# A change to a kernel

A Trainium2 kernel in Tile for eight cores. Each change is traced through the code before it is run; then its result is given, and at the end why.

## The inputs

From the reference program:

~~~python
D_MODEL = 1024
BATCH = 1
SEQ = 2048
DEPTH = 1
GRID_W = 64
CTX_LEN = 256
ROPE_THETA = 10000.0
Q_BLOCK = 128
EPS = 1e-6
MLA_HEADS = 6
MLA_NOPE = 64
MLA_ROPE = 32
MLA_V = 64
MLA_Q_RANK = 256
MLA_KV_RANK = 128
GQA_HEADS = 6
GQA_KV_HEADS = 2
GQA_HEAD_DIM = 64
CONV_WIDTH = 256
D_FF = 4 * D_MODEL
MLA_OUT = MLA_HEADS * MLA_V
GQA_OUT = GQA_HEADS * GQA_HEAD_DIM
MIX_WIDTH = MLA_OUT + GQA_OUT + CONV_WIDTH
GQA_KV_W = GQA_KV_HEADS * GQA_HEAD_DIM
KV_COLS = MLA_KV_RANK + MLA_ROPE + 2 * GQA_KV_W
Q_COLS = MLA_Q_RANK + GQA_HEADS * GQA_HEAD_DIM
IN_COLS = KV_COLS + Q_COLS + 3 * CONV_WIDTH
ALPHA = (2.0 * DEPTH) ** 0.25
BETA = (8.0 * DEPTH) ** -0.25
N_MOD = 6
kernel_name = "hybrid_mla_gqa_shortconv_dit_trunk"
_drawn_inputs = setup_float32
def setup_float32(seed: int = 0) -> dict:
    key = jax.random.key(0)
    ks = jax.random.split(key, 24)
    nrm = jax.random.normal
    f32 = jnp.float32
    d = D_MODEL
    return {
        "x": nrm(ks[0], (BATCH, SEQ, d), f32),
        "c": nrm(ks[1], (BATCH, d), f32),
        "ctx": nrm(ks[2], (BATCH, CTX_LEN, d), f32),
        "c_ctx": nrm(ks[3], (d,), f32),
        "w_ada": nrm(ks[4], (DEPTH, d, N_MOD * d), f32) * (0.5 * d ** -0.5),
        "b_ada": nrm(ks[5], (DEPTH, N_MOD * d), f32) * 0.01,
        "w_in": nrm(ks[6], (DEPTH, d, IN_COLS), f32) * d ** -0.5,
        "g_cq": 1.0 + 0.1 * nrm(ks[7], (DEPTH, MLA_Q_RANK), f32),
        "w_uq": nrm(ks[8], (DEPTH, MLA_Q_RANK, MLA_HEADS * (MLA_NOPE + MLA_ROPE)), f32) * MLA_Q_RANK ** -0.5,
        "g_ckv": 1.0 + 0.1 * nrm(ks[9], (DEPTH, MLA_KV_RANK), f32),
        "w_ukv": nrm(ks[10], (DEPTH, MLA_KV_RANK, MLA_HEADS * (MLA_NOPE + MLA_V)), f32) * MLA_KV_RANK ** -0.5,
        "g_qn": 1.0 + 0.1 * nrm(ks[11], (DEPTH, GQA_HEAD_DIM), f32),
        "g_kn": 1.0 + 0.1 * nrm(ks[12], (DEPTH, GQA_HEAD_DIM), f32),
        "w_conv": nrm(ks[13], (DEPTH, 3, CONV_WIDTH), f32) * 3.0 ** -0.5,
        "w_o": nrm(ks[14], (DEPTH, MIX_WIDTH, d), f32) * (BETA * MIX_WIDTH ** -0.5),
        "ln1_g": 1.0 + 0.1 * nrm(ks[15], (DEPTH, d), f32),
        "ln1_b": 0.02 * nrm(ks[16], (DEPTH, d), f32),
        "w_mlp1": nrm(ks[17], (DEPTH, d, D_FF), f32) * d ** -0.5,
        "w_mlp2": nrm(ks[18], (DEPTH, D_FF, d), f32) * (BETA * D_FF ** -0.5),
        "ln2_g": 1.0 + 0.1 * nrm(ks[19], (DEPTH, d), f32),
        "ln2_b": 0.02 * nrm(ks[20], (DEPTH, d), f32),
    }
def setup_float32(seed=0):
    import zlib
    import numpy as np
    out = dict(_drawn_inputs(seed))
    spreads = {}
    factors = {'ctx': 8.0,
     'c_ctx': 8.0,
     'b_ada': 6.302,
     'g_cq': 8.0,
     'w_uq': 7.373,
     'g_ckv': 8.0,
     'g_qn': 8.0,
     'g_kn': 8.0,
     'ln1_b': 2.875,
     'ln2_b': 2.957}
    for name, (base, spread) in spreads.items():
        noise = np.random.default_rng([zlib.crc32(name.encode()), seed]).standard_normal(out[name].shape)
        drawn = base * np.exp(spread * noise) if base else spread * noise
        out[name] = __import__('jax').numpy.asarray(drawn.astype(out[name].dtype))
    for name, factor in factors.items():
        out[name] = (out[name] * factor).astype(out[name].dtype)
    return out
def setup_inputs():
    return {k: jnp.asarray(v).astype(jnp.bfloat16) for k, v in setup_float32(0).items()}
~~~

## The kernel

This version passes the check below. Parts that the changes do not touch are left out, as marked.

~~~python
import numpy as np
import concourse.bass as bass
import concourse.tile as tile
from concourse import mybir
from concourse.libnrt import PhysicalAddress, get_dma_mask_from_physical, logical_to_physical_core_id
BF = mybir.dt.bfloat16
FH = mybir.dt.float16
F32 = mybir.dt.float32
ACT = mybir.ActivationFunctionType
ALU = mybir.AluOpType
AX = mybir.AxisListType
ALPHA = 2.0 ** 0.25
EPS = 1e-6
ET = mybir.EngineType
S = 2048
RG = [list(range(8))]
def input_shard_spec():
    ax = ("core_a", "core_b", "hbm")
    return {
        "x": (None, ax, None),
        "ctx": (None, ax, None),
        "c": (None, ax),
        "c_ctx": (ax,),
        "w_ada": (None, ax, None),
    }
def _tables():
    pos = np.arange(S)
    row, col = pos // 64, pos % 64
    def cs(dim):
        nf = dim // 4
        inv = 10000.0 ** (-np.arange(nf, dtype=np.float64) / nf)
        ang = np.concatenate([row[:, None] * inv, col[:, None] * inv], axis=-1)
        cos = np.repeat(np.cos(ang), 2, axis=1).T
        sin = np.repeat(np.sin(ang), 2, axis=1).T.copy()
        sin[0::2] *= -1.0
        return cos, sin
    c64, s64 = cs(64)
    c32, s32 = cs(32)
    g = np.stack([np.tile(c64, (2, 1)), np.tile(s64, (2, 1))], axis=1)
    m = np.stack([np.tile(c32, (4, 1)), np.tile(s32, (4, 1))], axis=1)
    return g.astype(np.float16), m.astype(np.float16)
def kernel(tc: tile.TileContext, ins: dict, outs: list) -> None:
# ... lines 43 to 58 left out
    with ExitStack() as es:
        cp = es.enter_context(tc.sbuf_pool(name="const", bufs=1))
        big = es.enter_context(tc.sbuf_pool(name="big", bufs=1))
        wk = es.enter_context(tc.sbuf_pool(name="wk", bufs=2))
        ps = es.enter_context(tc.psum_pool(name="ps", bufs=1))
        def S1(shape, dt=F32, name="s1"):
            return ps.tile(shape, dt, tag="s1", bufs=2, name=name)
        def S2(shape, dt=F32, name="s2"):
            return ps.tile(shape, dt, tag="s2", bufs=3, name=name)
        def PV(shape, dt=F32, name="pv"):
            return ps.tile(shape, dt, tag="pv", bufs=1, name=name)
        M1 = cp.tile([128, 8, 32], F32, name="M1")
        M2 = cp.tile([128, 8, 32], F32, name="M2")
        KG = big.tile([128, 2, 2304], FH, tag="KG", name="KG")
        KT2 = [big.tile([128, 3, 2304], FH, tag=f"B{i + 1}", name=f"KT{i}") for i in range(2)]
        VG = big.tile([128, 8, 2, 130], FH, tag="VG", name="VG")
        VM = big.tile([128, 8, 2, 390], FH, tag="C", name="VM")
        VCGr = big.tile([32, 8, 130], FH, tag="VCGr", name="VCGr")
        VCMr = big.tile([32, 8, 390], FH, tag="VCMr", name="VCMr")
        HB = cp.tile([128, 10, 4], FH, name="HB")
        man = ExitStack()
        man.enter_context(tc.manual_schedule(engines={ET.PE, ET.Activation, ET.DVE, ET.Pool, ET.SP}))
        ccr = cp.tile([128, 2], BF, name="ccr")
        wada = big.tile([128, 6144], BF, tag="wada", name="wada")
        cstt = cp.tile([128, 3, 128], FH, name="cstt")
        ident = cstt[:, 0, :]
        swp = cstt[:, 1, :]
        xin = big.tile([128, 2, 1024], BF, tag="xin", name="xin")
        zin = big.tile([32, 1024], BF, tag="KTs", name="zin")
        winA = big.tile([128, 8, 1056], BF, tag="A1", name="winA")
        winB = big.tile([128, 8, 768], BF, tag="A2", name="winB")
        winv = ins["w_in"][0].rearrange("(j p) c -> p j c", p=128)
        prA = cp.tile([48, 128], BF, name="prA")
        prC = cp.tile([5, 128], BF, name="prC")
        prB = cp.tile([22, 128], BF, name="prB")
        rg = cp.tile([128, 2, 256], FH, name="rg")
        rm = cp.tile([128, 2, 256], FH, name="rm")
        wukv = cp.tile([128, 768], BF, name="wukv")
        wuq = cp.tile([128, 2, 576], BF, name="wuq")
# ... lines 98 to 111 left out
        warm = cp.tile([128, 512], BF, name="warm")
        nc.vector.memset(warm[:], 1.0)
        epsc = cp.tile([128, 2], F32, name="epsc")
        nc.vector.memset(epsc[:, 0:1], EPS)
        nc.vector.memset(epsc[:, 1:2], EPS / ALPHA ** 2)
        onesf = cp.tile([128, 128], BF, name="onesf")
        nc.vector.memset(onesf[:], 1.0)
        bonesf = cp.tile([128, 128], BF, name="bonesf")
# ... lines 120 to 124 left out
        CC = ccs.enter_context(tc.collective(
            replica_groups=RG,
            shared_outs=[M1[:], M2[:], KG[0:64], KT2[0][0:96], KT2[1][0:96], VG[:], VM[:], VCGr[:], VCMr[:], HB[:]], sems=8))
        def send(k, dst, src, pat):
            return CC.remote_dma_broadcast_einops(dst, src, remote_sem=CC.sems[k], repeat=pat)
        def heat(n):
            w = PV([128, 512], name="wm")
            for _ in range(n):
                nc.tensor.matmul(w[:], lhsT=warm[:, 0:128], rhs=warm[:], start=True, stop=True)
        sc = cp.tile([128, 2], F32, name="sc")
# ... lines 135 to 137 left out
        sh = cp.tile([128, 2], FH, name="sh")
# ... lines 139 to 144 left out
        ads = cp.tile([128, 32], F32, name="ads")
# ... lines 146 to 159 left out
        identb = cp.tile([128, 128], BF, name="identb")
        nc.vector.tensor_copy(identb[:], ident)
        PAD16 = 33632256.0
        KTs = big.tile([96, 6, 288], FH, tag="KTs2", name="KTs")
        KGs = big.tile([64, 2, 288], FH, tag="KGs", name="KGs")
        VGs = big.tile([128, 2, 2, 65], FH, tag="VGs", name="VGs")
        VMs = big.tile([128, 2, 6, 65], FH, tag="VMs", name="VMs")
        VCGs = big.tile([32, 2, 65], FH, tag="VCGs", name="VCGs")
        VCMs = big.tile([32, 6, 65], FH, tag="VCMs", name="VCMs")
        QT = big.tile([128, 6, 256], FH, tag="QT", name="QT")
        QG = big.tile([128, 6, 256], FH, tag="QG", name="QG")
        AM = [cp.tile([128, 2, 128], FH, name=f"AM{i}") for i in range(2)]
# ... lines 172 to 179 left out
        def pad(e, K, r0):
            e.memset(K[r0:128].rearrange("p h c -> p (h c)").bitcast(F32), PAD16)
# ... lines 182 to 193 left out
        for j in range(8):
            nc.tensor.transpose(tpc[:, j, :], zin[:, j * 128:(j + 1) * 128], identb[0:32, 0:32])
        pps = PV([128, 64], BF, name="pps")
        nc.tensor.transpose(pps[:, 0:48], prA[:], identb[0:48, 0:48])
        pT = cp.tile([128, 48], F32, name="pT")
        nc.vector.tensor_copy(pT[:], pps[:, 0:48])
        bT = pT[:, 0:48]
        nc.vector.tensor_scalar(pT[:, 8:16], pT[:, 8:16], 1.0, None, op0=ALU.add)
        heat(7)
        ppc = PV([128, 64], BF, name="ppc")
        nc.tensor.transpose(ppc[:, 0:5], prC[:], identb[0:5, 0:5])
        pC = cp.tile([128, 5], F32, name="pC")
        gqs = cp.tile([128, 3], F32, name="gqs")
        Mx = cp.tile([128, 16, 2], F32, name="Mx")
        nc.vector.tensor_reduce(Mx[:].rearrange("p t c -> p (t c)"), M1[:].rearrange("p r f -> p f r"), AX.X, ALU.add)
        nc.vector.tensor_tensor(Mx[:], Mx[:], bT[:, 0:16].unsqueeze(2).to_broadcast([128, 16, 2]), op=ALU.add)
        uT = big.tile([128, 8, 288], FH, tag="uT", name="uT")
        ct = wk.tile([128, 8, 32], F32, tag="t1", name="ct")
        JO = [0, 4, 1, 5, 2, 6, 3, 7]
        for j in JO:
            tp = tps[j // 4]
            jj = j % 4
            if j < 4:
                nc.vector.tensor_scalar(uT[:, j, 0:256], tp[:, jj, :], Mx[:, 8 + j, 0:1], Mx[:, j, 0:1], op0=ALU.mult, op1=ALU.add)
            else:
                nc.scalar.activation(uT[:, j, 0:256], tp[:, jj, :], ACT.Identity, scale=Mx[:, 8 + j, 0:1], bias=Mx[:, j, 0:1])
            if j == 0:
                nc.vector.tensor_tensor(ct[:], tpc[:], Mx[:, 8:16, 1:2].to_broadcast([128, 8, 32]), op=ALU.mult)
                nc.vector.tensor_tensor(uT[:, :, 256:288], ct[:], Mx[:, 0:8, 1:2].to_broadcast([128, 8, 32]), op=ALU.add)
        def proj(ps_ap, c0, n, rows=288):
            for k, j in enumerate(JO):
                l = winA[:, j, c0:c0 + n] if c0 < 1056 else winB[:, j, c0 - 1056:c0 - 1056 + n]
                nc.tensor.matmul(ps_ap, lhsT=l, rhs=uT[:, j, 0:rows], start=(k == 0), stop=(k == 7))
        def square(pp, rows):
            sq = wk.tile([128, rows], BF, tag="sq", bufs=3, name="sq")
            nc.scalar.activation(sq[:], pp, ACT.Square)
            return sq
        def stat(sqs, onesm, rows, mk):
            st = mk([128, rows], name="st")
            for i, sq in enumerate(sqs):
                nc.tensor.matmul(st[:], lhsT=onesm, rhs=sq[:], start=(i == 0), stop=(i == len(sqs) - 1))
            return st
        def rstd(st, n, rows):
            r = wk.tile([128, rows], F32, tag="rstd", bufs=3, name="rstd")
            nc.scalar.activation(r[:], st[:], ACT.Ln, scale=1.0 / n, bias=epsc[:, 0:1])
            nc.scalar.activation(r[:], r[:], ACT.Exp, scale=-0.5)
            return r
        nc.vector.tensor_copy(pC[:], ppc[:, 0:5])
        nc.vector.tensor_scalar(gqs[:, 0:1], pC[:, 2:3], 0.125, None, op0=ALU.mult)
# ... lines 243 to 247 left out
        def vgt(t):
            nn = 128 if t < 2 else 32
            for j in range(8):
                nc.tensor.matmul(vg[0:nn, t, :], lhsT=uT[:, j, t * 128:t * 128 + nn], rhs=winA[:, j, 288:416], start=(j == 0), stop=(j == 7))
        def sendK(k, K, Ks):
            n1 = send(k, K[:, :, 0:2048].rearrange("p h (r c) -> p h r c", r=8), Ks[:, :, 0:256], "R p h f -> S p h R f")
            n2 = send(k, K[:, :, 2048:2304].rearrange("p h (r c) -> p h r c", r=8), Ks[:, :, 256:288], "R p h f -> S p h R f")
            CC.wait_inc(CC.sems[k], n1 + n2, acquire=[K])
        def sendV(k, V, Vs, VCr, VCs):
            n1 = send(k, V[:].rearrange("p r t c -> p r (t c)"), Vs[:].rearrange("p t h c -> p (t h c)"), "R p f -> S p R f")
            n2 = send(k, VCr[:], VCs[:].rearrange("p h c -> p (h c)"), "R p f -> S p R f")
            CC.wait_inc(CC.sems[k], n1 + n2, acquire=[V[:], VCr[:]])
        VCG = big.tile([128, 2, 130], FH, tag="VCG", name="VCG")
        VCM = big.tile([128, 2, 390], FH, tag="VCM", name="VCM")
# ... lines 262 to 265 left out
        def gq_proj(jj):
            if jj == 2:
                gqp[2] = S2([128, 256], name="gq2")[:]
            proj(gqp[jj], 672 + jj * 128, 128, rows=256)
            sqq.append(square(gqp[jj], 256))
        gqn = [None] * 3
        rq_ = [None] * 3
        def gq_fin(jj, st):
            rq_[jj] = rstd(st, 64, 256)
        def gq_nrm(jj):
            gqn[jj] = wk.tile([128, 256], FH, tag="gqn", bufs=2, name="gqn")
            nc.vector.scalar_tensor_tensor(gqn[jj][:], gqp[jj], gqs[:, 0:1], rq_[jj][:], op0=ALU.mult, op1=ALU.mult)
        def gq_rope(jj):
            rq = S2([128, 256], name="rq")
            nc.tensor.matmul(rq[:], lhsT=swp, rhs=gqn[jj][:], start=True, stop=True)
            t1 = wk.tile([128, 256], F32, tag="t1", name="t1")
            t2 = wk.tile([128, 256], F32, tag="t2", name="t2")
            nc.gpsimd.tensor_tensor(t1[:], gqn[jj][:], rg[:, 0, :], op=ALU.mult)
            nc.vector.tensor_tensor(t2[:], rq[:], rg[:, 1, :], op=ALU.mult)
            for i in range(2):
                q = slice(i * 64, i * 64 + 64)
                nc.vector.tensor_tensor(QG[0:64, jj * 2 + i, :], t1[q], t2[q], op=ALU.add)
        stg = stat([sqg], bonesf[:], 288, PV)
        r_g = rstd(stg, 64, 288)
        gq_proj(0)
        gkn = wk.tile([128, 288], FH, tag="gkn", bufs=1, name="gkn")
        nc.vector.scalar_tensor_tensor(gkn[:], gk[:], pC[:, 1:2], r_g[:], op0=ALU.mult, op1=ALU.mult)
        vgt(0)
        st0 = stat([sqq[0]], bonesf[:], 256, S2)
        rot = PV([128, 256], name="rot")
        nc.tensor.matmul(rot[:], lhsT=swp, rhs=gkn[:, 0:256], start=True, stop=True)
        t1 = wk.tile([128, 256], F32, tag="t1", name="t1")
        t2 = wk.tile([128, 256], F32, tag="t2", name="t2")
        nc.vector.tensor_tensor(t1[:], gkn[:, 0:256], rg[:, 0, :], op=ALU.mult)
        for h in range(2):
            nc.scalar.copy(KGs[0:64, h, 256:288], gkn[h * 64:h * 64 + 64, 256:288])
        gq_fin(0, st0)
        gq_proj(1)
        nc.vector.tensor_tensor(t2[:], rot[:], rg[:, 1, :], op=ALU.mult)
        for h in range(2):
            q = slice(h * 64, h * 64 + 64)
            nc.vector.tensor_tensor(KGs[0:64, h, 0:256], t1[q], t2[q], op=ALU.add)
        sendK(1, KG[0:64], KGs)
        nc.vector.memset(winB[0:1, 0, 0:2], 0.0)
# ... lines 310 to 312 left out
        vgt(2)
        st1 = stat([sqq[1]], bonesf[:], 256, PV)
        nc.scalar.copy(VCGs[:, :, 0:64], vg[0:32, 2, :].rearrange("p (h c) -> p h c", h=2))
        gq_fin(1, st1)
        nc.scalar.copy(VGs[:, :, :, 0:64], vg[:, 0:2, :].rearrange("p t (h c) -> p t h c", h=2))
        gq_rope(0)
# ... lines 319 to 333 left out
        ckn = big.tile([128, 288], FH, tag="ckn", name="ckn")
        nc.scalar.copy(ckn[:], ck[:])
        pk = wk.tile([128, 288], FH, tag="pk", bufs=1, name="pk")
        kps = wk.tile([96, 288], FH, tag="kps", bufs=1, name="kps")
        kpr = wk.tile([96, 288], FH, tag="kpr", bufs=1, name="kpr")
        wuv = wukv[:].rearrange("p (h c) -> p h c", c=128)[:, :, 64:128]
        cqn = big.tile([128, 2, 256], FH, tag="cqn", name="cqn")
        X = {}
        def m_stat():
            stc = stat([sqc], onesf[:], 288, PV)
            X["rc"] = rstd(stc, 128, 288)
        def m_kp():
            kp = S2([128, 288], name="kp")
            for jj in range(2):
                for a in range(4):
                    nc.tensor.matmul(kp[32 * a:32 * a + 32, :], lhsT=winA[:, 2 * a + jj, 128:160], rhs=uT[:, 2 * a + jj, 0:288], start=(jj == 0), stop=(jj == 1))
            nc.scalar.copy(pk[:], kp[:])
        def m_ckn():
            nc.vector.scalar_tensor_tensor(ckn[:], ckn[:], pC[:, 0:1], X["rc"][:], op0=ALU.mult, op1=ALU.mult)
        def m_kpr():
            rot2 = PV([128, 256], name="rot2")
            kp2 = S2([128, 288], name="kp2")
            nc.tensor.matmul(kp2[64:96, :], lhsT=cstt[:, 2, 0:32], rhs=pk[:], start=True, stop=True)
            nc.tensor.matmul(rot2[64:96, :], lhsT=cstt[:, 2, 32:64], rhs=pk[:, 0:256], start=True, stop=True)
            nc.scalar.copy(kps[64:96], kp2[64:96, :])
            u1 = wk.tile([96, 256], F32, tag="t1", name="u1")
            u2 = wk.tile([96, 256], F32, tag="t2", name="u2")
            nc.gpsimd.tensor_tensor(u1[64:96], kps[64:96, 0:256], rm[64:96, 0, :], op=ALU.mult)
            nc.vector.tensor_tensor(u2[64:96], rot2[64:96, :], rm[64:96, 1, :], op=ALU.mult)
            nc.vector.tensor_tensor(kpr[64:96, 0:256], u1[64:96], u2[64:96], op=ALU.add)
            nc.scalar.copy(kpr[64:96, 256:288], kps[64:96, 256:288])
        def m_kn(h):
            kn = S2([128, 288], name="kn")
            for a in range(2):
                c = (h + a) * 128
                nc.tensor.matmul(kn[64 * a:64 * a + 64, :], lhsT=wukv[:, c:c + 64], rhs=ckn[:], start=True, stop=True)
            for a in range(2):
                nc.scalar.copy(KTs[0:64, h + a, :], kn[64 * a:64 * a + 64, :])
        def m_pe(i):
            nc.scalar.copy(KTs[64:96, 3 * i:3 * i + 3, :], kpr[64:96, :].unsqueeze(1).to_broadcast([32, 3, 288]))
            sendK(3 + 2 * i, KT2[i][0:96], KTs[:, 3 * i:3 * i + 3, :])
        def m_vp(t):
            nn = 128 if t < 2 else 32
            vp = S2([128, 6, 64], name="vp")
            nc.tensor.matmul(vp[0:nn], lhsT=ckn[:, t * 128:t * 128 + nn], rhs=wuv, start=True, stop=True)
            nc.scalar.copy(VMs[:, t, :, 0:64] if t < 2 else VCMs[:, :, 0:64], vp[0:nn])
        def m_v():
            sendV(4, VM, VMs, VCMr, VCMs)
            for i in range(4):
                nc.sync.dma_start(VCM[32 * i:32 * i + 32, :, :], VCMr[:].rearrange("p (t i) c -> p t i c", i=4)[:, :, i, :])
        def q_cq(i):
            cqp[i] = S2([128, 256], name="cq")[:]
            proj(cqp[i], 416 + i * 128, 128, rows=256)
            X["sq%d" % i] = square(cqp[i], 256)
            nc.scalar.copy(cqn[:, i, :], cqp[i])
        def q_stat():
            stq = stat([X["sq0"], X["sq1"]], onesf[:], 256, PV)
            X["rq"] = rstd(stq, 256, 256)
        def q_cqn():
            for i in range(2):
                nc.vector.scalar_tensor_tensor(cqn[:, i, :], cqn[:, i, :], gqs[:, 1 + i:2 + i], X["rq"][:], op0=ALU.mult, op1=ALU.mult)
        mixT = big.tile([128, 8, 256], FH, tag="mixT", name="mixT")
        prx = big.tile([128, 2, 258], FH, name="prx")
        pr = prx[:, :, 1:257]
        cbs = big.tile([128, 2, 256], FH, name="cbs")
        chs = [None, None]
        def conv_a(j):
            a = S2([128, 256], name="cva")
            proj(a[:], 1056 + j * 128, 128, rows=256)
            chs[j] = wk.tile([128, 256], FH, tag="sq", bufs=3, name="chs")
            nc.scalar.copy(chs[j][:], a[:])
        def conv_b(j):
            a = S2([128, 256], name="cvc")
            proj(a[:], 1568 + j * 128, 128, rows=256)
            nc.scalar.copy(pr[:, j, :], a[:])
            nc.gpsimd.tensor_tensor(pr[:, j, :], pr[:, j, :], chs[j][:], op=ALU.mult)
        def conv_c(j):
            b = S2([128, 256], name="cvb")
            proj(b[:], 1312 + j * 128, 128, rows=256)
            nc.scalar.copy(cbs[:, j, :], b[:])
        def halo():
            hal = cp.tile([128, 2, 2], FH, name="hal")
            nc.gpsimd.tensor_copy(hal[:, 0, :], pr[:, :, 0])
            nc.gpsimd.tensor_copy(hal[:, 1, :], pr[:, :, 255])
            n = send(7, HB[:, 1:9, :], hal[:].rearrange("p a b -> p (a b)"), "R p f -> S p R f")
            CC.wait_inc(CC.sems[7], n, acquire=[HB[:]])
        ad2 = {}
        def ada2(q):
            if q == 0:
                ad2["p"] = S2([128, 32], name="adp2")
                ad2["s"] = cp.tile([128, 32], F32, name="ads2")
            for t in range(q * 16, q * 16 + 16):
                nc.tensor.matmul(ad2["p"][:, t:t + 1], lhsT=wada[:, 2048 + t * 128:2048 + (t + 1) * 128], rhs=sh[:, 0:1], start=True, stop=True)
            if q == 1:
                nc.scalar.copy(ad2["s"][:], ad2["p"][:])
                n = send(6, M2[:], ad2["s"][:], "R p f -> S p R f")
                CC.wait_inc(CC.sems[6], n, acquire=[M2[:]])
        def mq(h):
            qp = S2([128, 256], name="qp")
            for i in range(2):
                for a in range(2):
                    c = (h + a) * 96
                    nc.tensor.matmul(qp[64 * a:64 * a + 64, :], lhsT=wuq[:, i, c:c + 64], rhs=cqn[:, i, :], start=(i == 0), stop=(i == 1))
            for a in range(2):
                nc.scalar.copy(QT[0:64, h + a, :], qp[64 * a:64 * a + 64, :])
        qr = {}
        def mq_pe(h, nh):
            qp = S2([128, 256], name="qpe")
            for i in range(2):
                for a in range(nh):
                    c = (h + a) * 96 + 64
                    nc.tensor.matmul(qp[32 * a:32 * a + 32, :], lhsT=wuq[:, i, c:c + 32], rhs=cqn[:, i, :], start=(i == 0), stop=(i == 1))
            qr[h] = wk.tile([128, 256], FH, tag="gqn", bufs=2, name="qr")
            nc.scalar.copy(qr[h][0:32 * nh], qp[0:32 * nh, :])
        def mq_rope(h, nh):
            n = 32 * nh
            rq = S2([128, 256], name="rqm")
            nc.tensor.matmul(rq[0:n, :], lhsT=swp[0:n, 0:n], rhs=qr[h][0:n, :], start=True, stop=True)
            t1 = wk.tile([128, 256], F32, tag="t1", name="t1")
            t2 = wk.tile([128, 256], F32, tag="t2", name="t2")
            nc.gpsimd.tensor_tensor(t1[0:n], qr[h][0:n, :], rm[0:n, 0, :], op=ALU.mult)
            nc.vector.tensor_tensor(t2[0:n], rq[0:n, :], rm[0:n, 1, :], op=ALU.mult)
            for a in range(nh):
                r = slice(32 * a, 32 * a + 32)
                nc.gpsimd.tensor_tensor(QT[64:96, h + a, :], t1[r], t2[r], op=ALU.add)
        W = {}
        def load(nm, tag, shape, src):
            W[nm] = big.tile(shape, BF, tag=tag, name=nm)
            nc.sync.dma_start(W[nm][:], src)
        pB = cp.tile([128, 22], F32, name="pB")
        def params2():
            pps2 = S2([128, 64], BF, name="pps2")
            nc.tensor.transpose(pps2[:, 0:22], prB[:], identb[0:22, 0:22])
            nc.scalar.copy(pB[:], pps2[:, 0:22])
        Mv = cp.tile([128, 32], F32, name="Mv")
        uA = cp.tile([128, 8], F32, name="uA")
        uB = cp.tile([128, 8], F32, name="uB")
        Mvh = cp.tile([128, 32], FH, name="Mvh")
        def mods():
            nc.gpsimd.tensor_tensor(M2[:, 0:4], M2[:, 0:4], M2[:, 4:8], op=ALU.add)
            nc.gpsimd.tensor_tensor(M2[:, 0:2], M2[:, 0:2], M2[:, 2:4], op=ALU.add)
            nc.gpsimd.tensor_tensor(Mv[:], M2[:, 0], M2[:, 1], op=ALU.add)
            nc.gpsimd.tensor_tensor(Mv[:], Mv[:], pT[:, 16:48], op=ALU.add)
            nc.gpsimd.tensor_copy(Mvh[:, 8:32], Mv[:, 8:32])
            nc.gpsimd.tensor_scalar(Mvh[:, 0:8], Mv[:, 0:8], 1.0 / ALPHA, None, op0=ALU.mult)
            t14 = cp.tile([128, 8], F32, name="t14")
            nc.gpsimd.tensor_scalar(t14[:], Mv[:, 16:24], 1.0, None, op0=ALU.add)
            nc.gpsimd.tensor_tensor(uA[:], t14[:], pB[:, 6:14], op=ALU.mult)
            nc.gpsimd.tensor_tensor(uB[:], t14[:], pB[:, 14:22], op=ALU.mult)
            nc.gpsimd.tensor_tensor(uB[:], uB[:], Mv[:, 8:16], op=ALU.add)
        rows = {}
        mrow = nc.dram_tensor("mrow", [2, 1024], FH)
        def bcrow(i, ci, nm):
            rows[nm] = big.tile([128, 1024], FH, tag=nm, name=nm)
            nc.sync.dma_start(mrow[i, :].rearrange("(j p) -> p j", p=128), Mvh[:, ci * 8:ci * 8 + 8])
            nc.sync.dma_start(rows[nm][:], mrow[i, :].partition_broadcast(128))
        def conv_pool():
            nc.gpsimd.tensor_copy(prx[:, :, 0], HB[:, bass.ds(pidv, 1), 2:4].rearrange("p o c -> p (o c)"))
            nc.gpsimd.tensor_copy(prx[:, :, 257], HB[:, bass.ds(pidv + 2, 1), 0:2].rearrange("p o c -> p (o c)"))
            for j in range(2):
                acc = wk.tile([128, 256], F32, tag="t1", name="acc")
                tmp = wk.tile([128, 256], F32, tag="t2", name="tmp")
                nc.gpsimd.tensor_scalar(acc[:], prx[:, j, 0:256], pB[:, j:j + 1], None, op0=ALU.mult)
                for w in range(1, 3):
                    nc.gpsimd.tensor_scalar(tmp[:], prx[:, j, w:w + 256], pB[:, 2 * w + j:2 * w + j + 1], None, op0=ALU.mult)
                    nc.gpsimd.tensor_tensor(acc[:], acc[:], tmp[:], op=ALU.add)
                nc.gpsimd.tensor_tensor(mixT[:, 6 + j, :], acc[:], cbs[:, j, :], op=ALU.mult)
        def fold(eng, w, a, row):
            eng.tensor_tensor(w[:, a, :].bitcast(FH), w[:, a, :], rows[row][:], op=ALU.mult)
        def load_early():
            load("wo", "A2", [128, 8, 1024], ins["w_o"][0].rearrange("(j p) c -> p j c", p=128))
        def load_ln():
            W["lnr"] = big.tile([128, 4, 1024], BF, tag="VCMr", name="lnr")
            for i, nm in enumerate(["ln1_g", "ln1_b", "ln2_g", "ln2_b"]):
                nc.sync.dma_start(W["lnr"][:, i, :], ins[nm][0].partition_broadcast(128))
            for i in range(2):
                nc.gpsimd.tensor_scalar(W["lnr"][:, i, :].bitcast(FH), W["lnr"][:, i, :], ALPHA, None, op0=ALU.mult)
        T = {}
        def at(step, f, *args):
            T.setdefault(step, []).append((f, args))
# ... lines 514 to 533 left out
        for j in range(8):
            at(51, lambda j=j: fold(nc.gpsimd, W["wo"], j, "m2"))
        for j in range(6):
            at(52, lambda j=j: fold(nc.gpsimd, W["w2x"], j, "m5"))
# ... lines 538 to 542 left out
        O = big.tile([128, 2, 768], FH, tag="uT", name="O")
        order = list(range(6, 12)) + list(range(6))
        def hd(h):
            if h >= 6:
                g = h - 6
                return QG, g, KG, g // 3, 64, VG, VCG, g // 3
            return QT, h, KT2[h // 3], h % 3, 96, VM, VCM, h
        mxs = {}
        dq = []
        def p1_chunk(n):
            idx, c6 = divmod(n, 6)
            if idx >= 12:
                return
            Q, qi, K, ki, kd, _, _, _ = hd(order[idx])
            t, c = divmod(c6, 3)
            if c6 == 0:
                mxs[idx] = wk.tile([128, 2, 3], F32, tag="mx", bufs=3, name="mx")
            mx = mxs[idx]
            s = S1([128, 1024], name="s")
            l = Q[:, qi, t * 128:(t + 1) * 128]
            nc.tensor.matmul(s[:, 0:512], lhsT=l, rhs=K[:, ki, c * 768:c * 768 + 512], start=True, stop=True)
            nc.tensor.matmul(s[:, 512:768], lhsT=l, rhs=K[:, ki, c * 768 + 512:c * 768 + 768], start=True, stop=True)
            nc.vector.tensor_reduce(mx[:, t, c:c + 1], s[:, 0:768], AX.X, ALU.max)
            if idx == 11 and c == 2:
                A = AM[t]
                nm = wk.tile([128, 2], F32, tag="nm", bufs=3, name="nm")
                nc.vector.tensor_reduce(nm[:, 0:1], mx[:, t, :], AX.X, ALU.max, negate=True)
                nc.vector.tensor_scalar(A[:, t, 96:97], nm[:, 0:1], 0.0625, None, op0=ALU.mult)
                nc.vector.scalar_tensor_tensor(A[:, t, 97:98], nm[:, 0:1], 0.0625, A[:, t, 96:97], op0=ALU.mult, op1=ALU.subtract)
            elif c6 == 5:
                A = AM[0 if kd == 64 else 1]
                nm = wk.tile([128, 2], F32, tag="nm", bufs=3, name="nm")
                nc.vector.tensor_reduce(nm[:], mx[:], AX.X, ALU.max, negate=True)
                nc.vector.tensor_scalar(A[:, :, kd], nm[:], 0.0625, None, op0=ALU.mult)
                nc.vector.scalar_tensor_tensor(A[:, :, kd + 1], nm[:], 0.0625, A[:, :, kd], op0=ALU.mult, op1=ALU.subtract)
            elif dq:
                dq.pop(0)()
        def p1_fin(idx):
            if idx >= 12:
                return
            Q, qi, K, ki, kd, _, _, _ = hd(order[idx])
            A = AM[0 if kd == 64 else 1]
            mt = S2([128, 2, 128], name="mt")
            for t in range(2):
                nc.tensor.matmul(mt[:, t, :], lhsT=A[:, t, :], rhs=ident, start=True, stop=True)
            nc.scalar.copy(Q[kd:kd + 2, qi, :], mt[kd:kd + 2].rearrange("p t c -> p (t c)"))
        def p1_fin11(t):
            mt = S2([128, 128], name="mt")
            nc.tensor.matmul(mt[:], lhsT=AM[t][:, t, :], rhs=ident, start=True, stop=True)
            nc.scalar.copy(QT[96:98, order[11], t * 128:(t + 1) * 128], mt[96:98, :])
        LEAD = 9
        NS = 12
        Ps = {}
        pvs = {}
        def pv_group(idx, g):
# ... lines 598 to 602 left out
            P = Ps[idx]
            for e in range(2):
                kt = 2 * g + e
                v = V[:, kt // 2, kt % 2, vi * 65:vi * 65 + 65] if kt < 16 else VC[:, kt - 16, vi * 65:vi * 65 + 65]
                for t in range(2):
                    nc.tensor.matmul(pv[:, t, :], lhsT=P[:, kt, t * 128:(t + 1) * 128], rhs=v, start=(kt == 0 and t == 0), stop=(kt == 17), skip_group_check=True)
            if g == 8:
                pe = wk.tile([128, 2, 65], F32, tag="pe", name="pe")
                nc.scalar.copy(pe[:], pv[:])
                rc = wk.tile([128, 2], F32, tag="rc", name="rc")
                dq.append(lambda: nc.vector.reciprocal(rc[:], pe[:, :, 64]))
                def onorm():
                    for t in range(2):
                        nc.vector.tensor_scalar(O[:, t, h * 64:h * 64 + 64], pe[:, t, 0:64], rc[:, t:t + 1], None, op0=ALU.mult)
                dq.append(onorm)
        def tail_pair(j):
            tp = S2([128, 256], FH, name="tpo")
            for t in range(2):
                nc.tensor.transpose(tp[:, t * 128:(t + 1) * 128], O[:, t, j * 128:(j + 1) * 128], ident)
            nc.scalar.copy(mixT[:, j, :], tp[:])
        jorder = [6, 7, 3, 4, 5, 0, 1, 2]
        X["u2T"] = big.tile([128, 8, 256], FH, tag="KTs2", name="u2T")
        ys = []
        mvs = [wk.tile([128, 4], F32, tag="bmv", name="bmv") for t in range(2)]
        zns = [big.tile([128, 1024], FH, tag="zn%d" % t, name="zn") for t in range(2)]
        def y_new(t):
            ys.append(S1([128, 1024], name="y"))
        def y_part(t, c, k):
            cs_ = slice(c * 512, (c + 1) * 512)
            if k == 0:
                nc.tensor.matmul(ys[t][:, cs_], lhsT=identb[:], rhs=xin[:, t, cs_], start=True, stop=False)
            else:
                j = jorder[k - 1]
                nc.tensor.matmul(ys[t][:, cs_], lhsT=mixT[:, j, t * 128:(t + 1) * 128], rhs=W["wo"][:, j, cs_].bitcast(FH), start=False, stop=(k == 8))
        def stats(y, mv, st, ec):
            nc.vector.bn_aggr(mv[:, 0:2], st[:])
            nc.scalar.activation(mv[:, 2:3], mv[:, 1:2], ACT.Ln, bias=epsc[:, ec:ec + 1])
            nc.scalar.activation(mv[:, 3:4], mv[:, 2:3], ACT.Exp, scale=-0.5)
        def norm_v(t):
            for c in range(2):
                cs_ = slice(c * 512, (c + 1) * 512)
                nc.vector.tensor_scalar(zns[t][:, cs_], ys[t][:, cs_], mvs[t][:, 0:1], mvs[t][:, 3:4], op0=ALU.subtract, op1=ALU.mult)
        def norm(t, y, mv, dst):
            nc.vector.scalar_tensor_tensor(mv[:, 2:3], mv[:, 0:1], -1.0, mv[:, 3:4], op0=ALU.mult, op1=ALU.mult)
            nc.vector.tensor_scalar(dst[0], y[:, 0:512], mv[:, 0:1], mv[:, 3:4], op0=ALU.subtract, op1=ALU.mult)
            nc.scalar.activation(dst[1], y[:, 512:1024], ACT.Identity, scale=mv[:, 3:4], bias=mv[:, 2:3])
        def ustage(t, halves=(0, 1)):
            q = slice(t * 128, (t + 1) * 128)
            for half in halves:
                tp = S2([128, 4, 128], FH, name="tpu")
                for jj in range(4):
                    j = half * 4 + jj
                    nc.tensor.transpose(tp[:, jj, :], zns[t][:, j * 128:(j + 1) * 128], ident)
                for jj in range(4):
                    j = half * 4 + jj
                    if half:
                        nc.scalar.activation(X["u2T"][:, j, q], tp[:, jj, :], ACT.Identity, scale=uA[:, j:j + 1], bias=uB[:, j:j + 1])
                    else:
                        nc.vector.tensor_scalar(X["u2T"][:, j, q], tp[:, jj, :], uA[:, j:j + 1], uB[:, j:j + 1], op0=ALU.mult, op1=ALU.add)
        def axrow(t):
            nc.gpsimd.tensor_tensor(X["ax1"][:, t, :], zns[t][:], W["lnr"][:, 0, :].bitcast(FH), op=ALU.mult)
            nc.gpsimd.tensor_tensor(X["ax1"][:, t, :], X["ax1"][:, t, :], W["lnr"][:, 1, :].bitcast(FH), op=ALU.add)
        def mlp1(f, q0, qn):
            wt = W["w1q%d" % (f // 8)]
            fo = (f % 8) * 128
            hp = S2([128, 256], name="hp")
            for j in range(8):
                nc.tensor.matmul(hp[:, 0:qn], lhsT=wt[:, j, fo:fo + 128], rhs=X["u2T"][:, j, q0:q0 + qn], start=(j == 0), stop=(j == 7))
            rl = wk.tile([128, 256], BF, tag="rl", bufs=3, name="rl")
            nc.scalar.activation(rl[:, 0:qn], hp[:, 0:qn], ACT.Relu)
            if qn == 128 and q0 == 0 and f >= 2:
                nc.scalar.activation(X["rT"][f // 16][:, f % 16, 0:128], rl[:, 0:128], ACT.Square)
                return
            nc.vector.tensor_tensor(X["rT"][f // 16][:, f % 16, q0:q0 + qn], rl[:, 0:qn], rl[:, 0:qn], op=ALU.mult)
        def bns(t):
            st = wk.tile([128, 2, 6], F32, tag="bst", name="bst")
            for c in range(2):
                nc.vector.bn_stats(st[:, c, :], ys[t][:, c * 512:(c + 1) * 512])
            return st
        TS = [(t, i, list(range(4 * g, min(4 * g + 4, 18)))) for t in range(2) for i in (10, 11) for g in range(5)]
        def tail_step(n):
            if n >= len(TS):
                return
            t, i, kts = TS[n]
            Q, qi, K, ki, kd, _, _, _ = hd(order[i])
            if t == 0 and kts[0] == 0:
                Ps[i] = big.tile([128, 18, 256], FH, tag="P", bufs=2, name="P")
            s = S2([128, 4, 128], name="sT")
            for e, kt in enumerate(kts):
                nc.tensor.matmul(s[:, e, :], lhsT=K[:, ki, kt * 128:(kt + 1) * 128], rhs=Q[:, qi, t * 128:(t + 1) * 128], start=True, stop=True)
            nc.scalar.activation(Ps[i][:, kts[0]:kts[-1] + 1, t * 128:(t + 1) * 128], s[:, 0:len(kts), :], ACT.Exp)
        def tail_pv(n):
            if n < 0 or n >= len(TS):
                return
            t, i, kts = TS[n]
            h = order[i]
            _, _, _, _, _, V, VC, vi = hd(h)
            if kts[0] == 0:
                pvs[i] = PV([128, 65], name="pv")
            pv = pvs[i]
            for kt in kts:
                v = V[:, kt // 2, kt % 2, vi * 65:vi * 65 + 65] if kt < 16 else VC[:, kt - 16, vi * 65:vi * 65 + 65]
                nc.tensor.matmul(pv[:], lhsT=Ps[i][:, kt, t * 128:(t + 1) * 128], rhs=v, start=(kt == 0), stop=(kt == 17))
            if kts[-1] == 17:
                rc = wk.tile([128, 2], F32, tag="rc", name="rc")
                nc.vector.reciprocal(rc[:, 0:1], pv[:, 64:65])
                nc.vector.tensor_scalar(O[:, t, h * 64:h * 64 + 64], pv[:, 0:64], rc[:, 0:1], None, op0=ALU.mult)
        def tail_tile(j, t, cpy=nc.vector.tensor_copy):
            tp = S2([128, 128], FH, name="tpo")
            nc.tensor.transpose(tp[:], O[:, t, j * 128:(j + 1) * 128], ident)
            cpy(mixT[:, j, t * 128:(t + 1) * 128], tp[:])
        if True:
            PRO = {
# ... lines 716 to 731 left out
            for step in range(10 * 9 + 2):
# ... lines 733 to 735 left out
                if idx < 10:
                    h = order[idx]
                    Q, qi, K, ki, kd, _, _, _ = hd(h)
                    if g == 0:
                        Ps[idx] = big.tile([128, 18, 256], FH, tag="P", bufs=2, name="P")
                    s = S2([128, 2, 256], name="sT")
                    for e in range(2):
                        kt = 2 * g + e
                        nc.tensor.matmul(s[:, e, :], lhsT=K[:, ki, kt * 128:(kt + 1) * 128], rhs=Q[:, qi, :], start=True, stop=True)
                    nc.scalar.activation(Ps[idx][:, 2 * g:2 * g + 2, :], s[:], ACT.Exp)
                else:
                    tail_step(g)
                tgt = min(72, LEAD + ((step + 1) * 7) // 10)
                while done < tgt:
                    p1_chunk(done)
                    done += 1
                    if done % 6 == 0 and done < 72:
                        pend.append((done // 6 - 1, step + 3))
                while pend and pend[0][1] <= step:
                    p1_fin(pend.pop(0)[0])
                if step >= 2:
                    pidx, pg = divmod(step - 2, 9)
                    pv_group(pidx, pg)
                if g == 3 and idx >= 3 and idx % 2 == 1:
                    tail_pair(order[idx - 3] // 2)
            assert not pend, pend
            yq = [(t, c, k) for t in range(2) for k in range(8) for c in range(2)]
            for n in range(2, 22):
                tail_step(n)
                if n == 2:
                    y_new(0)
                    while dq:
                        dq.pop(0)()
                if n == 3:
                    p1_fin11(0)
                if n == 6:
                    p1_fin11(1)
                tail_pv(n - 2)
                if n == 3:
                    y_new(1)
                if n >= 3:
                    for _ in range(2):
                        if yq and (yq[0][0] == 0 or n >= 14):
                            y_part(*yq.pop(0))
                if n == 9:
                    tail_pair(order[8] // 2)
                if n == 13:
                    tail_tile(2, 0)
                if n == 14:
                    y_part(0, 0, 8)
                    y_part(0, 1, 8)
                    st0 = bns(0)
                    nc.vector.bn_aggr(mvs[0][:, 0:2], st0[:])
                if n == 17:
                    nc.scalar.activation(mvs[0][:, 2:3], mvs[0][:, 1:2], ACT.Ln, bias=epsc[:, 1:2])
                    nc.scalar.activation(mvs[0][:, 3:4], mvs[0][:, 2:3], ACT.Exp, scale=-0.5)
                    norm_v(0)
            while yq:
                y_part(*yq.pop(0))
        load("w1q2", "C", [128, 8, 1024], w1v[:, :, 2048:3072])
        load("w1q3", "B2", [128, 8, 1024], w1v[:, :, 3072:4096])
        X["ax1"] = big.tile([128, 2, 1024], FH, tag="QT", name="ax1")
        X["rT"] = [big.tile([128, 16, 256], BF, tag="P", bufs=2, name="rT") for _ in range(2)]
        ustage(0, (0,))
        tail_tile(2, 1, nc.scalar.copy)
        ustage(0, (1,))
        axrow(0)
        y_part(1, 0, 8)
        y_part(1, 1, 8)
        st1 = wk.tile([128, 2, 6], F32, tag="bst", name="bst")
        nc.vector.bn_stats(st1[:, 0, :], ys[1][:, 0:512])
        mlp1(0, 0, 128)
        nc.vector.bn_stats(st1[:, 1, :], ys[1][:, 512:1024])
        nc.vector.bn_aggr(mvs[1][:, 0:2], st1[:])
        mlp1(1, 0, 128)
        mlp1(2, 0, 128)
        nc.scalar.activation(mvs[1][:, 2:3], mvs[1][:, 1:2], ACT.Ln, bias=epsc[:, 1:2])
        nc.scalar.activation(mvs[1][:, 3:4], mvs[1][:, 2:3], ACT.Exp, scale=-0.5)
        mlp1(3, 0, 128)
        norm_v(1)
        for f in range(4, NS - 2):
            mlp1(f, 0, 128)
        ustage(1)
        for f in range(NS - 2, NS):
            mlp1(f, 0, 128)
        axrow(1)
        for f in range(NS):
            mlp1(f, 128, 128)
        w2m = [(W["w2x"], a) for a in range(6)] + [(W["w2k"], a) for a in range(4)]
        load("w2a", "A2", [128, 8, 1024], w2v[:, 10:18, :])
        w2m += [(W["w2a"], a) for a in range(8)]
        for f in range(NS, 32):
            mlp1(f, 0, 256)
            if f == NS:
# ... lines 830 to 837 left out
        OUTs = big.tile([128, 2, 1024], BF, tag="mixT", name="OUTs")
        OUTr = [big.tile([128, 8, 1024], BF, tag=g, name="OUTr") for g in ("C", "B2")]
        zf = big.tile([128, 1024], F32, tag="xin", name="zf")
        for t in range(2):
            y = S1([128, 1024], name="y2")
            st = wk.tile([128, 4, 6], F32, tag="bst", name="bst")
            mv = wk.tile([128, 4], F32, tag="bmv", name="bmv")
            for lo, hi in ((0, 512), (512, 768), (768, 1024)) if t else ((0, 512), (512, 1024)):
                cs_ = slice(lo, hi)
                res = t == 0 or lo == 0
                if not res:
                    nc.tensor.matmul(y[:, cs_], lhsT=ident, rhs=X["ax1"][:, t, cs_], start=True, stop=False)
                for f in range(32):
                    tl, a = w2m[f]
                    nc.tensor.matmul(y[:, cs_], lhsT=X["rT"][f // 16][:, f % 16, t * 128:(t + 1) * 128], rhs=tl[:, a, cs_].bitcast(FH), start=(res and f == 0), stop=(f == 31))
                if res:
                    nc.vector.tensor_tensor(zf[:, cs_], y[:, cs_], X["ax1"][:, t, cs_], op=ALU.add)
                for k in range(lo // 256, hi // 256):
                    kk = slice(k * 256, (k + 1) * 256)
                    nc.vector.bn_stats(st[:, k, :], zf[:, kk] if res else y[:, kk])
            nc.vector.bn_aggr(mv[:, 0:2], st[:])
            nc.scalar.activation(mv[:, 2:3], mv[:, 1:2], ACT.Ln, bias=epsc[:, 0:1])
            nc.scalar.activation(mv[:, 3:4], mv[:, 2:3], ACT.Exp, scale=-0.5)
            def zg(lo, hi):
                nc.vector.scalar_tensor_tensor(zf[:, lo:hi], zf[:, lo:hi], mv[:, 0:1], W["lnr"][:, 2, lo:hi], op0=ALU.subtract, op1=ALU.mult)
            def zo(lo, hi):
                nc.vector.scalar_tensor_tensor(OUTs[:, t, lo:hi], zf[:, lo:hi], mv[:, 3:4], W["lnr"][:, 3, lo:hi], op0=ALU.mult, op1=ALU.add)
            if t == 0:
                zg(0, 1024)
                zo(0, 1024)
            else:
                zg(0, 256)
                nc.gpsimd.tensor_scalar(mv[:, 2:3], mv[:, 0:1], mv[:, 3:4], -1.0, op0=ALU.mult, op1=ALU.mult)
                zo(0, 256)
                zh = zf[:, 512:1024].bitcast(FH)[:, 0:512]
                nc.scalar.activation(zh, y[:, 512:1024], ACT.Identity, scale=mv[:, 3:4], bias=mv[:, 2:3])
                zg(256, 512)
                zo(256, 512)
                for k in range(2):
                    kk, ck_ = slice(k * 256, k * 256 + 256), slice(512 + k * 256, 768 + k * 256)
                    nc.vector.tensor_tensor(zh[:, kk], zh[:, kk], W["lnr"][:, 2, ck_], op=ALU.mult)
                    nc.vector.tensor_tensor(OUTs[:, t, ck_], zh[:, kk], W["lnr"][:, 3, ck_], op=ALU.add)
            ov = out[0].rearrange("(r t p) d -> t p r d", t=2, p=128)
            if t == 1:
# ... lines 882 to 888 left out
        PC = [slice(256 * k, 256 * k + 256) for k in range(4)]
        with tc.collective(replica_groups=RG, shared_outs=[OUTr[1][:]], sems=4) as cl:
            for arm in tc.SwitchCoreId([ET.Pool, ET.SP, ET.Activation], n=128):
# ... lines 892 to 894 left out
                if rank:
                    mask = get_dma_mask_from_physical(arm.pa.phys, phys)
                    for c, cs_ in enumerate(PC):
                        cl.remote_dma(OUTr[1][:, rank, cs_], OUTs[:, 1, cs_], remote_sem=cl.sems[c], pid=pa.pnc, routing_id=pa.rid, dma_engine_mask=mask)
                else:
                    cl.wait_entry_barrier(synchronizes=())
                    tot = 0
                    for r in range(1, 8):
                        src = logical_to_physical_core_id(arm.logical + r, arm.node_id_4, trn_type="TRN2")
                        tot += bin(get_dma_mask_from_physical(src, phys)).count("1")
                    for c, cs_ in enumerate(PC):
                        cl.wait_inc(cl.sems[c], tot, acquire=[OUTr[1][:, 1:8, cs_]])
                        e = nc.sync if c % 2 else nc.scalar
                        e.dma_start(ov[1][:, 0, cs_], OUTs[:, 1, cs_])
                        nc.sync.dma_start(ov[1][0:64, 1:8, cs_], OUTr[1][0:64, 1:8, cs_])
                        nc.scalar.dma_start(ov[1][64:128, 1:8, cs_], OUTr[1][64:128, 1:8, cs_])
~~~

## The check

Each version is built for the chip and then run in the instruction-level simulator with its race detector on. The run must end, and the outputs must be finite and agree with the reference within bounds. A version can fail by a data race, a semaphore race, a deadlock, NaN or inf, wrong values, a read of memory that it has not written, or a refusal by the build. The simulator fills memory that was never written with NaN and refuses most reads of bytes that still belong to an earlier tile. Tile gives a tile its slot at its first write; tiles of one tag take their slots in the order in which the code first writes them, while other ready work may be reordered; a deadlock over slots is found when the kernel is built.

## Change 1, to the kernel above

~~~diff
--- before.py
+++ after.py
@@ -629,23 +629,10 @@
             ys.append(S1([128, 1024], name="y"))
         def y_part(t, c, k):
             cs_ = slice(c * 512, (c + 1) * 512)
-            if k == 0:
-                nc.tensor.matmul(ys[t][:, cs_], lhsT=identb[:], rhs=xin[:, t, cs_], start=True, stop=False)
-            else:
-                j = jorder[k - 1]
-                nc.tensor.matmul(ys[t][:, cs_], lhsT=mixT[:, j, t * 128:(t + 1) * 128], rhs=W["wo"][:, j, cs_].bitcast(FH), start=False, stop=(k == 8))
-        def stats(y, mv, st, ec):
-            nc.vector.bn_aggr(mv[:, 0:2], st[:])
-            nc.scalar.activation(mv[:, 2:3], mv[:, 1:2], ACT.Ln, bias=epsc[:, ec:ec + 1])
-            nc.scalar.activation(mv[:, 3:4], mv[:, 2:3], ACT.Exp, scale=-0.5)
+            j = jorder[k]
+            nc.tensor.matmul(ys[t][:, cs_], lhsT=mixT[:, j, t * 128:(t + 1) * 128], rhs=W["wo"][:, j, cs_].bitcast(FH), start=(k == 0), stop=(k == 7))
         def norm_v(t):
-            for c in range(2):
-                cs_ = slice(c * 512, (c + 1) * 512)
-                nc.vector.tensor_scalar(zns[t][:, cs_], ys[t][:, cs_], mvs[t][:, 0:1], mvs[t][:, 3:4], op0=ALU.subtract, op1=ALU.mult)
-        def norm(t, y, mv, dst):
-            nc.vector.scalar_tensor_tensor(mv[:, 2:3], mv[:, 0:1], -1.0, mv[:, 3:4], op0=ALU.mult, op1=ALU.mult)
-            nc.vector.tensor_scalar(dst[0], y[:, 0:512], mv[:, 0:1], mv[:, 3:4], op0=ALU.subtract, op1=ALU.mult)
-            nc.scalar.activation(dst[1], y[:, 512:1024], ACT.Identity, scale=mv[:, 3:4], bias=mv[:, 2:3])
+            nc.vector.tensor_scalar(zns[t][:], zns[t][:], mvs[t][:, 0:1], mvs[t][:, 3:4], op0=ALU.subtract, op1=ALU.mult)
         def ustage(t, halves=(0, 1)):
             q = slice(t * 128, (t + 1) * 128)
             for half in halves:
@@ -674,11 +661,10 @@
                 nc.scalar.activation(X["rT"][f // 16][:, f % 16, 0:128], rl[:, 0:128], ACT.Square)
                 return
             nc.vector.tensor_tensor(X["rT"][f // 16][:, f % 16, q0:q0 + qn], rl[:, 0:qn], rl[:, 0:qn], op=ALU.mult)
-        def bns(t):
-            st = wk.tile([128, 2, 6], F32, tag="bst", name="bst")
-            for c in range(2):
-                nc.vector.bn_stats(st[:, c, :], ys[t][:, c * 512:(c + 1) * 512])
-            return st
+        def zstat(t, c, st):
+            cs_ = slice(c * 512, (c + 1) * 512)
+            nc.vector.tensor_tensor(zns[t][:, cs_], ys[t][:, cs_], xin[:, t, cs_], op=ALU.add)
+            nc.vector.bn_stats(st[:, c, :], zns[t][:, cs_])
         TS = [(t, i, list(range(4 * g, min(4 * g + 4, 18)))) for t in range(2) for i in (10, 11) for g in range(5)]
         def tail_step(n):
             if n >= len(TS):
@@ -759,7 +745,7 @@
                 if g == 3 and idx >= 3 and idx % 2 == 1:
                     tail_pair(order[idx - 3] // 2)
             assert not pend, pend
-            yq = [(t, c, k) for t in range(2) for k in range(8) for c in range(2)]
+            yq = [(t, c, k) for t in range(2) for k in range(7) for c in range(2)]
             for n in range(2, 22):
                 tail_step(n)
                 if n == 2:
@@ -782,11 +768,14 @@
                 if n == 13:
                     tail_tile(2, 0)
                 if n == 14:
-                    y_part(0, 0, 8)
-                    y_part(0, 1, 8)
-                    st0 = bns(0)
+                    y_part(0, 0, 7)
+                    y_part(0, 1, 7)
+                    st0 = wk.tile([128, 2, 6], F32, tag="bst", name="bst")
+                    zstat(0, 0, st0)
+                if n == 16:
+                    zstat(0, 1, st0)
                     nc.vector.bn_aggr(mvs[0][:, 0:2], st0[:])
-                if n == 17:
+                if n == 19:
                     nc.scalar.activation(mvs[0][:, 2:3], mvs[0][:, 1:2], ACT.Ln, bias=epsc[:, 1:2])
                     nc.scalar.activation(mvs[0][:, 3:4], mvs[0][:, 2:3], ACT.Exp, scale=-0.5)
                     norm_v(0)
@@ -800,12 +789,12 @@
         tail_tile(2, 1, nc.scalar.copy)
         ustage(0, (1,))
         axrow(0)
-        y_part(1, 0, 8)
-        y_part(1, 1, 8)
+        y_part(1, 0, 7)
+        y_part(1, 1, 7)
         st1 = wk.tile([128, 2, 6], F32, tag="bst", name="bst")
-        nc.vector.bn_stats(st1[:, 0, :], ys[1][:, 0:512])
+        zstat(1, 0, st1)
         mlp1(0, 0, 128)
-        nc.vector.bn_stats(st1[:, 1, :], ys[1][:, 512:1024])
+        zstat(1, 1, st1)
         nc.vector.bn_aggr(mvs[1][:, 0:2], st1[:])
         mlp1(1, 0, 128)
         mlp1(2, 0, 128)
~~~

### Trace

1. The diff, hunk by hunk.
   - `y_part`: the identity matmul on `xin` is dropped. `k` now runs 0 to 7 with `j = jorder[k]`, `start=(k == 0)`, `stop=(k == 7)`. It touches PSUM tag `s1`, `mixT` and `W["wo"]`.
   - `stats` and `norm` are removed. `norm_v` becomes one in-place `tensor_scalar` on `zns[t]`.
   - `bns` is replaced by `zstat`: `zns = ys + xin`, then `bn_stats` on `zns`.
   - `yq`: `k` in `range(7)` instead of `range(8)`.
   - n == 14, 16, 17/19: final `y_part` calls with k = 7, `st0` allocated inline, `zstat` split over n = 14 and 16, Ln/Exp/`norm_v` moved to n = 19.
   - After the loop: `y_part(1, c, 7)` and `zstat(1, c, st1)`.

2. Does each accumulation group still cover the same terms? `jorder = [6, 7, 3, 4, 5, 0, 1, 2]` has eight entries. Before, k = 0 was the residual and k = 1..8 gave `jorder[0..7]`; now k = 0..7 gives the same eight. Each half `cs_` is 512 fp32, which is 2 KiB and one bank, and has its own `start=True` at k = 0. The Trainium skill's PSUM page says a first matmul clears the bits of its own 2 KiB bank only, so the two interleaved halves do not clear each other. The group structure is complete.

3. Is the residual still added exactly once? `zstat` writes `zns[t][:, cs_] = ys[t][:, cs_] + xin[:, t, cs_]`. The matmul with `identb` contributed the same bf16 `xin`. The sum is the same up to an fp16 rounding, about 2^-11 relative, before a normalisation whose output was already fp16. One input is in PSUM and one in SBUF, all 128 partitions start at quadrant 0, and the output is fp16 in SBUF, so the VectorE limit of one PSUM tensor input is met.

4. Is `xin` still live at the later reads? `zf` takes tag `xin` with one buffer, and is first written in the second MLP stage. `zstat(1, 1, st1)` stands before `mlp1(1, 0, 128)`, well ahead of that write. The slot passes on only after that reader, so this closes.

5. Is the in-place `norm_v` safe? Source and destination are the identical access pattern `zns[t][:]`, so no element is written before its own read. A hazard from a shifted overlap does not arise. The scalars `mvs[t][:, 0:1]` and `mvs[t][:, 3:4]` are fp32 and share a dtype. For t = 0, `bn_aggr` at n = 16 writes columns 0 and 1, and Ln/Exp at n = 19 write 2 and 3 before use.

6. Dropping one `k` shifts the schedule of `y_part`. Does each `mixT[:, j]` still get written before its read? The loop pops two entries per trip from n = 3, both halves of one k:
   - n = 3: k = 0, j = 6 (before: the residual, no `mixT` read).
   - n = 4: k = 1, j = 7.
   - n = 5: k = 2, j = 3.
   - n = 6: k = 3, j = 4.
   - n = 7: k = 4, j = 5.
   - n = 8: k = 5, j = 0.
   - n = 9: k = 6, j = 1.

   The entries for t = 0 end there, and those for t = 1 wait for n >= 14. So every `mixT` column block is read one trip earlier than before.

7. The writers come next. `order = [6, 7, 8, 9, 10, 11, 0, 1, 2, 3, 4, 5]`. In the step loop, `tail_pair(order[idx - 3] // 2)` runs at g == 3 for odd idx:
   - idx 3 uses `order[0]` = 6, j = 3.
   - idx 5 uses `order[2]` = 8, j = 4.
   - idx 7 uses `order[4]` = 10, j = 5.
   - idx 9 uses `order[6]` = 0, j = 0.

   The range has 92 steps, so idx 10 only reaches g = 1 and adds none. Blocks 6 and 7 come from `conv_pool`, whose place in the schedule lies in lines left out; its writes sit on Pool and the matmul depends on them through the tile. Blocks 3, 4, 5 and 0 are all written before n = 3.

8. Block 1 is left. Its writer is `if n == 9: tail_pair(order[8] // 2)`, with `order[8]` = 2, giving j = 1. That line is untouched: the hunk headers run -759/+745 and -782/+768, both an offset of 14, so nothing between them moved. Inside the body of trip n = 9 the sequence is `tail_step(9)`, `tail_pv(7)`, the two `y_part` pops, and only then the `n == 9` block. Does the read precede the write?

9. It does. At n = 9 the pops are `y_part(0, 0, 6)` and `y_part(0, 1, 6)`, each with `lhsT=mixT[:, 1, 0:128]`. `tail_pair(1)`, which issues the transpose and `nc.scalar.copy(mixT[:, 1, :], tp[:])`, is written after them. In the old version the read of block 1 was k = 7 at n = 10, one trip after the write, so the margin was exactly the trip that the change removed. A dependency tracker working from access history sees a read followed by a write, so it orders the copy behind the matmuls and does not repair the order.

10. Could an earlier write have filled block 1? The printed writes to `mixT` are `mixT[:, 6 + j, :]` in `conv_pool`, `mixT[:, j, :]` in `tail_pair`, and block 2 in `tail_tile`. No printed memset covers it. Tag `mixT` in a one-buffer pool has one printed other user, `OUTs`, much later, so the bytes hold no earlier valid result. Both matmuls read never-written bytes on every schedule that respects the written order on TensorE.

11. The remaining places, briefly. For block 2, t = 0, `tail_tile(2, 0)` at n = 13 precedes `y_part(0, c, 7)` at n = 14. For t = 1, the 14 entries drain over n = 14 to 20, and k = 6 falls at n = 20, after block 1 exists. `tail_tile(2, 1, nc.scalar.copy)` precedes `y_part(1, c, 7)`. `zstat(0, 1, st0)` at n = 16 comes after the group for bank 1 has stopped. `stats` and `norm` have no printed caller, and `bns` had only the replaced one; lines 830 to 837 are not shown.

12. Weighing. The arithmetic, operand legality and `xin` lifetime close. The one certain fault is step 9: at n = 9, `y_part` for t = 0 consumes `mixT[:, 1, 0:128]` before `tail_pair(1)` has written it. It is first met as a read of memory never written. If that read itself were let through, the NaN fill would enter `ys[0]`, then `zns[0]` and the first row tile's output. The forecast is failure by the unwritten read, with NaN as the nearest alternative description.

Verdict before the run: it reads memory that it has not written, or goes out of bounds (chance of passing: 3 in 100).

### Result

The version read memory that it had not written, or went out of bounds.

~~~text
concourse.bass_interp.WorkerFailure: Worker process crashed during simulation: 1 (exit code 1), 2 (exit code 1), 3 (exit code 1), 4 (exit code 1), 5 (exit code 1), 6 (exit code 1), 7 (exit code 1), 8 (exit code 1)
Worker 1 raised RuntimeError: Attempt to read data for sbuf tensor mixT_453 (id: 79) accessed memory that's uninitialized
(The other workers' errors are in this exception's `raised`, and on stderr.)
~~~

## Trying a fix

Step 9 already finds this: the message names `mixT`, and block 1 is read by `y_part(0, 0, 6)` in trip 9 before `tail_pair(order[8] // 2)`. The transposed block must be issued one trip earlier; `O` for heads 2 and 3 is complete after the `dq` flush at n == 2.

~~~diff
--- before.py
+++ after.py
@@ -764,5 +764,5 @@
                         if yq and (yq[0][0] == 0 or n >= 14):
                             y_part(*yq.pop(0))
-                if n == 9:
+                if n == 8:
                     tail_pair(order[8] // 2)
                 if n == 13:
~~~

Block 1 is now written at the end of trip 8, and both halves of k = 6 read it in trip 9. The `s2` rotation gains no tile; one moves a trip earlier, behind score tiles whose Exp is already issued. Blocks 0, 2, 3, 4 and 5 are written in time. Remaining risks are left-out users of tags `zn0` and `zn1`, the place of `conv_pool`, and the fp16 rounding before the norm. They look small. Chance of passing: 90 in 100.

The patched version passed the check.

The pass confirms that block 1's late writer was the fault in the simulator; the patched version was not run on a chip. The patch cures it: the transposes and copy now precede the reads in the written order, so Tile makes the reads wait for the copy. It keeps all of the change and gives up only the later place of `tail_pair`. That `conv_pool` writes in time rested on left-out lines, as the forecast said of its place.

## Why change 1 failed

The rule comes from the code and the message: Tile orders a read that is issued first before a later write, and cannot make the write earlier. In the passing kernel the residual used k = 0, so block 1 was read at n = 10, one trip after its write. On a chip the matmuls would take stale SBUF bytes and give wrong values (not run), so it is not only the checker that objects.

The trace in hindsight. The forecast was right, and by the real cause. Steps 8 and 9 decided it.

Step 6 is false in "every `mixT` column block is read one trip earlier": block 2 for t = 0 was read by `y_part(0, c, 8)` at n = 14 and is still read at n = 14, now as k = 7, and for t = 1 after the loop in both versions. The finding does not rest on it.

The place of `conv_pool` rested on left-out lines, as step 7 said. The pass of the patched version confirms in the simulator what the trace found on `xin`, the in-place `norm_v` and block 2, and that `conv_pool` writes blocks 6 and 7 in time. The NaN path in step 12 was not run.

To carry over. When a term is removed from a list that a loop consumes at a fixed rate, recount the trip of every later read and compare it with the trip, and the place within the trip, of each writer that is pinned to a loop number.
